# A change to a kernel

A Trainium2 kernel in raw Bass. Each change is traced through the code before it is run; then its result is given, and at the end why.

## The inputs

From the reference program:

~~~python
D_MODEL = 1024
BATCH = 1
SEQ = 256
DEPTH = 2
GRID_W = 64
HEAD_DIM = 64
ATTN_HEADS = 8
ATTN_KV_HEADS = 2
ATTN_WIDTH = ATTN_HEADS * HEAD_DIM
KV_WIDTH = ATTN_KV_HEADS * HEAD_DIM
HY_HEADS = 4
HY_WIDTH = HY_HEADS * HEAD_DIM
HY_ORDER = 2
FN_GROUPS = 4
FN_WIDTH = FN_GROUPS * HEAD_DIM
D_MIX = ATTN_WIDTH + HY_WIDTH + FN_WIDTH
HY_PROJ = (HY_ORDER + 1) * HY_WIDTH
IN_COLS = ATTN_WIDTH + 2 * KV_WIDTH + HY_PROJ + FN_WIDTH
Q_BLOCK = 128
ROPE_THETA = 10000.0
SHORT_CONV = 3
HY_BANDS = 8
HY_POS_FEATS = 1 + 2 * HY_BANDS
HY_FILTER_WIDTH = 64
HY_FILTERS = HY_ORDER * 2 * HY_WIDTH
HY_FAST_DECAY_PCT = 0.3
HY_SLOW_DECAY_PCT = 1.5
HY_DECAY_TARGET = 1e-2
PEER_KEYS = 128
PEER_EXPERTS = PEER_KEYS * PEER_KEYS
PEER_HEADS = 8
PEER_DK = 256
PEER_TOPK = 16
PEER_TOKEN_BLOCK = 128
EPS = 1e-6
kernel_name = 'hybrid_attn_hyena_fnet_peer_encoder'
_drawn_inputs = setup_inputs
def setup_inputs(seed: int = 0) -> dict:
    key = jax.random.key(seed)
    ks = jax.random.split(key, 32)
    def nrm(k, shape, scale):
        return jax.random.normal(k, shape, jnp.float32) * scale
    def gain(k, shape):
        return 1.0 + 0.02 * jax.random.normal(k, shape, jnp.float32)
    return {
        'x': nrm(ks[0], (BATCH, SEQ, D_MODEL), 1.0),
        'norm1_g': gain(ks[1], (DEPTH, D_MODEL)),
        'w_in': nrm(ks[2], (DEPTH, D_MODEL, IN_COLS), D_MODEL ** -0.5),
        'q_norm_g': gain(ks[3], (DEPTH, HEAD_DIM)),
        'k_norm_g': gain(ks[4], (DEPTH, HEAD_DIM)),
        'hy_conv_w': nrm(ks[5], (DEPTH, SHORT_CONV, HY_PROJ), SHORT_CONV ** -0.5),
        'hy_conv_b': nrm(ks[6], (DEPTH, HY_PROJ), 0.02),
        'hy_w1': nrm(ks[7], (DEPTH, HY_POS_FEATS, HY_FILTER_WIDTH), HY_POS_FEATS ** -0.5),
        'hy_b1': nrm(ks[8], (DEPTH, HY_FILTER_WIDTH), 0.02),
        'hy_freq1': gain(ks[9], (DEPTH, HY_FILTER_WIDTH)),
        'hy_w2': nrm(ks[10], (DEPTH, HY_FILTER_WIDTH, HY_FILTER_WIDTH), HY_FILTER_WIDTH ** -0.5),
        'hy_b2': nrm(ks[11], (DEPTH, HY_FILTER_WIDTH), 0.02),
        'hy_freq2': gain(ks[12], (DEPTH, HY_FILTER_WIDTH)),
        'hy_w3': nrm(ks[13], (DEPTH, HY_FILTER_WIDTH, HY_FILTERS), HY_FILTER_WIDTH ** -0.5),
        'hy_bias': nrm(ks[14], (DEPTH, HY_ORDER, HY_WIDTH), 0.1),
        'fn_w': nrm(ks[15], (DEPTH, FN_GROUPS, HEAD_DIM, HEAD_DIM), HEAD_DIM ** -0.5),
        'fn_b': nrm(ks[16], (DEPTH, FN_WIDTH), 0.02),
        'mix_norm_g': gain(ks[17], (DEPTH, D_MIX)),
        'w_out': nrm(ks[18], (DEPTH, D_MIX, D_MODEL), D_MIX ** -0.5),
        'norm2_g': gain(ks[19], (DEPTH, D_MODEL)),
        'peer_w_query': nrm(ks[20], (DEPTH, D_MODEL, PEER_HEADS * PEER_DK), D_MODEL ** -0.5),
        'peer_sub_keys': nrm(ks[21], (DEPTH, 2, PEER_HEADS, PEER_KEYS, PEER_DK // 2), (PEER_DK // 2) ** -0.5),
        'peer_u': nrm(ks[22], (DEPTH, PEER_EXPERTS, D_MODEL), D_MODEL ** -0.5),
        'peer_v': nrm(ks[23], (DEPTH, PEER_EXPERTS, D_MODEL), PEER_HEADS ** -0.5),
        'final_g': gain(ks[24], (D_MODEL,)),
    }
def setup_inputs(seed=0):
    import zlib
    import numpy as np
    out = dict(_drawn_inputs(seed))
    spreads = {}
    factors = {'hy_freq2': 2.676, 'final_g': 2.815}
    for name, (base, spread) in spreads.items():
        noise = np.random.default_rng([zlib.crc32(name.encode()), seed]).standard_normal(out[name].shape)
        drawn = base * np.exp(spread * noise) if base else spread * noise
        out[name] = __import__('jax').numpy.asarray(drawn.astype(out[name].dtype))
    for name, factor in factors.items():
        out[name] = (out[name] * factor).astype(out[name].dtype)
    return out
~~~

## The kernel

This version passes the check below. Parts that the changes do not touch are left out, as marked.

~~~python
from contextlib import ExitStack
import concourse.bass as bass
from concourse import mybir
ALU = mybir.AluOpType
ACT = mybir.ActivationFunctionType
AX = mybir.AxisListType
F32 = mybir.dt.float32
F32R = mybir.dt.float32r
U32 = mybir.dt.uint32
P = 128
DEPTH = 2
SEQ = 256
D = 1024
TB = SEQ // P
DT = D // P
HEAD = 64
HEADS, KV_HEADS = 8, 2
A_W, KV_W, HY_W, FN_W = 512, 128, 256, 256
QKV = A_W + 2 * KV_W
# ... lines 20 to 24 left out
EPS = 1e-6
# ... lines 26 to 34 left out
KC = {"ident": 0, "iota": 128, "ones": 256, "cos": 384, "sin": 512, "neg_half": 640, "not_first": 641, "iota16": 642}
# ... lines 36 to 44 left out
PROBS_T, MIXED_SQ = 9984, 0
Y_SPEC, PROD = 8960, 19712
SPEC = 14592
ROPE_TAB = 17152
XN = 19712
PROBS = (6912, 7936, ROPE_TAB, ROPE_TAB + 1024)
P_QKV, P_T, FN_U = 21760, 23296, 24844
CONV, Z_T, ROPE, QN = 25356, 26892, 27404, 28684
Q_T, K_T, FN_P = 29964, 30988, 31500
# ... lines 54 to 57 left out
B0, A0, O0, Q0, U0, V0, TILES = 0, 8, 16, 24, 40, 168, 296
OUT_ORDER = (6, 7, 0, 1, 2, 3, 4, 5)
EARLY = 40
GATE0, GROUPS = 48, 64
GATE1 = GATE0 + GROUPS
LO_POOL = 2 * (O0 + 8) + 2 * EARLY + 2 * GROUPS
# ... lines 64 to 70 stand in the diff
class Signal:
    def __init__(self, sem, per_layer):
        self.sem, self.per_layer = sem, per_layer
def at(signal, layer, count):
    return signal.sem, layer * signal.per_layer + count
def hybrid_encoder(nc, x_in, w_proj, sub_keys, tab_u, tab_v, pvec, pmat, gain_qk, kconst, cfilter,
                   cdft, final_g, out):
    with ExitStack() as ctx:
        def sb(name, shape, dt=F32):
            return ctx.enter_context(nc.sbuf_tensor(name, shape, dt))
        def sig(name, per_layer):
            return Signal(ctx.enter_context(nc.semaphore(name)), per_layer)
# ... lines 83 to 95 left out
        small = sb("small", [P, 192])
        dist_abs = sb("dist_abs", [P, 4, P])
        sums = sb("sums", [P, 2, 2, SEQ])
        ps = ctx.enter_context(nc.psum_tensor("ps", [P, 8, 512], F32))
# ... lines 100 to 106 left out
        ident = kc[:, KC["ident"]:KC["ident"] + P]
# ... lines 108 to 111 left out
        neg_half = kc[:, KC["neg_half"]:KC["neg_half"] + 1]
        iota16 = kc[:, KC["iota16"]:KC["iota16"] + TOPK]
        def par(name, i=0, rows=P):
            return pv[0:rows, PV[name] + i:PV[name] + i + 1]
        ss = small[:, 0:2]
        rinv = small[:, 2:4]
        ss20 = small[:, 4:24]
        r20 = small[:, 24:44]
        mx, nmx, rs, rrs = (small[:, c:c + 16] for c in range(128, 192, 16))
# ... lines 121 to 124 left out
        ms20 = small[:, 106:126]
# ... lines 126 to 141 left out
        def mat(name):
            return dft[:, CD[name]:CD[name] + 512].rearrange("p (b f) -> p b f", b=TB)
        xn = area(XN, 2048).rearrange("p (b d) -> p b d", b=TB)
        p_qkv = area(P_QKV, TB * QKV).rearrange("p (b n) -> p b n", b=TB)
        p_t = area(P_T, 6 * 258).rearrange("p (k t) -> p k t", k=6)
        fn_u = area(FN_U, 512).rearrange("p (k t) -> p k t", k=2)
# ... lines 148 to 153 left out
        rope = area(ROPE, 1280)
        rot = onef[:, 0:1280]
        gqk = area(GAIN_QK, 640)
        cos_g = area(ROPE_TAB, 1280).rearrange("p (b n) -> p b n", b=TB)
        sin_g = area(ROPE_TAB + 1280, 1280).rearrange("p (b n) -> p b n", b=TB)
        k_twice = picksf[:, 0:512].rearrange("p (b g e d) -> p b g e d", b=TB, g=2, e=2)
        q_t = area(Q_T, 1024).rearrange("p (k t) -> p k t", k=4)
        k_t = area(K_T, 512).rearrange("p (k t) -> p k t", k=2)
        probs = [area(start, 1024).rearrange("p (s k) -> p s k", s=4) for start in PROBS]
        probs_t = area(PROBS_T, 4096).rearrange("p (u b s q) -> p u b s q", u=4, b=TB, s=4)
        fn_p = area(FN_P, 1024).rearrange("p (b q m c) -> p b q m c", b=TB, q=2, m=2)
# ... lines 165 to 194 left out
        half_used = sig("half_used", 2 * TILES)
# ... lines 196 to 208 left out
        rope_tab_done = sig("rope_tab_done", 1)
# ... lines 210 to 218 left out
        chan_done = sig("chan_done", 4)
        qkv_done = sig("qkv_done", TB)
        qk_sq = sig("qk_sq", 4)
# ... lines 222 to 226 left out
        y_ready = sig("y_ready", 2)
        hyena_done = sig("hyena_done", 2)
        fn1_ready = sig("fn1_ready", 2)
# ... lines 230 to 238 stand in the diff
        att_ready = sig("att_ready", 4)
        max_done = sig("max_done", 4)
        exp_done = sig("exp_done", 4)
        probs_done = sig("probs_done", 4)
        pT_ready = sig("pT_ready", 4)
        pT_act = sig("pT_act", 4)
        pT_dve = sig("pT_dve", 4)
        attn_ready = sig("attn_ready", 4)
        attn_sq = sig("attn_sq", TB)
        mix_hi = sig("mix_hi", 4)
        mix_lo = sig("mix_lo", 4)
# ... lines 250 to 418 left out
        def _(pe):
            mm, tr = nc.tensor.matmul, nc.tensor.transpose
            pe.wait_ge(const_in.sem, 16)
            for l in range(DEPTH):
# ... lines 423 to 470 left out
                def channels(k):
                    for h in range(2):
                        in_halves(A0 + k, h)
                        for c in range(4 * h, 4 * h + 4):
                            bank = ps[:, c // 2, (c % 2) * 256:(c % 2) * 256 + 256]
                            col = slice((c % 4) * P, (c % 4 + 1) * P)
                            hi, lo = half(tab_hi, A0 + k, h)[:, col], half(tab_lo, A0 + k, h)[:, col]
                            mm(bank, hi, x_lo[:, k, :], start=(k == 0 and c % 2 == 0), stop=False,
                               skip_group_check=True)
                            mm(bank, hi, x_hi[:, k, :], start=False, stop=False, skip_group_check=True)
                            last = mm(bank, lo, x_hi[:, k, :], start=False, stop=(k == DT - 1), skip_group_check=True)
                        last.then_inc(half_used.sem, 1)
# ... lines 483 to 524 left out
                else:
# ... lines 526 to 537 left out
                    for k in range(DT):
                        qkv(k)
# ... lines 540 to 562 stand in the diff
                    else:
                        pe.wait_ge(*at(hyena_done, l, 1))
                    for b in range(TB):
                        for c in range(2):
                            last = tr(ps[:, 0, b * 256 + c * P:b * 256 + (c + 1) * P],
                                      conv[:, c, b * P:(b + 1) * P], ident)
                    last.then_inc(zT_ready.sem, 1)
# ... lines 570 to 575 stand in the diff
                                last = mm(ps[:, 1 + n, f * 256:(f + 1) * 256], mat(name)[:, b, f * P:(f + 1) * P],
                                          z_t[:, b, :], start=(b == 0), stop=(b == 1))
                    last.then_inc(u_spec_ready.sem, 1)
                def hyena_inverse(o):
                    pe.wait_ge(*at(y_spec_done, l, o + 1))
                    for c in range(2):
                        for n, name in enumerate(("icos", "isin")):
                            for f in range(2):
                                last = mm(ps[:, 0, c * 256:(c + 1) * 256], y_spec[:, n, f, c * P:(c + 1) * P],
# ... lines 585 to 591 stand in the diff
                                      fn_m[:, :, q, :], start=True, stop=True)
# ... lines 593 to 640 stand in the diff
                            last = mm(ps[:, bank, b:b + 1], mixed_sq[:, c, b * P:(b + 1) * P], ones[:, 0:1],
                                      start=(c == c0), stop=(c == c1 - 1))
                    last.then_inc(group_ready.sem, 1)
                def output_tile(n, banks, before=None):
                    c, first, final = OUT_ORDER[n], n in (0, 2), n in (1, 5)
                    for h, b in ((h, b) for h in range(2) for b in range(TB)):
# ... lines 647 to 656 left out
                        if b == 1:
                            last.then_inc(half_used.sem, 1)
                def output_last():
                    for b in range(TB):
                        tok = slice(b * P, (b + 1) * P)
                        for n in (6, 7):
                            c = OUT_ORDER[n]
                            for h in range(2):
                                if b == 0:
                                    in_halves(O0 + n, h)
                                if n == 6 and HYENA_BANKS[b][h] == HYENA_SUMS:
# ... lines 668 to 670 left out
                                mm(bank, x_hi[:, c, tok], lo, start=(n == 6), stop=False, skip_group_check=True)
                                mm(bank, x_hi[:, c, tok], hi, start=False, stop=False, skip_group_check=True)
                                last = mm(bank, x_lo[:, c, tok], hi, start=False, stop=(n == 7), skip_group_check=True)
                                if b == 1:
# ... lines 675 to 708 stand in the diff
                pe.wait_ge(*at(out_added, l, 4))
                pe.wait_ge(*at(hyena_sq, l, 1))
                group_sums(4, 6, HYENA_SUMS)
                pe.wait_ge(*at(mix_lo, l, 4))
# ... lines 713 to 716 left out
                for n in range(16):
                    part, k = n // 8, n % 8
                    pe.wait_ge(*at(h_hi, l, DT + k + 1))
                    pe.wait_ge(*at(h_lo, l, DT + (DT if part else k + 1)))
                    for h in range(2):
# ... lines 722 to 731 left out
                        last.then_inc(half_used.sem, 1)
# ... lines 733 to 860 left out
        def _(act):
            fn = nc.scalar.activation
            act.wait_ge(table_kept.sem, 1)
            fn(small[:, 125:126], small[:, 124:125], ACT.Square)
            for l in range(DEPTH):
                def upper(n, h, width=512):
                    if n >= 2:
                        act.wait_ge(*at(half_used, l, 2 * n - 2 if n in (A0, A0 + 1) else 2 * n + h - 3))
                    if h == 0:
                        act.wait_ge(*at(raw_in[n % 4], l, 16 * (n // 4 + 1)))
                    fn(half(tab_hi, n, h, width), half(raw, n, h, width), ACT.Copy).then_inc(hi_done.sem, 1)
                def square_sums():
                    for b in range(TB):
                        act.wait_ge(*at(layer_done, l, b + 1))
                        fn(x_lo[:, b * 4:(b + 1) * 4, :], x[:, b, :].rearrange("p (k t) -> p k t", k=4), ACT.Square,
                           accum_out=ss[:, b:b + 1]).then_inc(sq_sum.sem, 1)
                def transposed_upper(gain, ready, first):
                    for k in range(DT):
                        if k % 2 == 0:
                            act.wait_ge(*at(xT_ready, l, ready + k // 2 + 1))
                        fn(x_hi[:, k, :], ps[:, first + k // 2, (k % 2) * 256:(k % 2) * 256 + 256], ACT.Copy,
                           scale=par(gain, k)).then_inc(h_hi.sem, 1)
# ... lines 883 to 889 left out
                def sine(m, n):
                    act.wait_ge(*at(sine_arg, m, n + 1))
                    fn((f_h1, f_h2)[n], arg, ACT.Sin).then_inc(sine_done.sem, 1)
                def filter_squares(m, b):
                    act.wait_ge(*at(filt_done, m, b + 1))
                    fn(filt_sq[:, b, :, :, :], filt[:, b, :, :, :], ACT.Square).then_inc(filt_sq_done.sem, 1)
                def filter_root(m, bank):
                    act.wait_ge(*at(f_norm_ready, m, 1))
                    fn(f_rn, ps[:, bank, :], ACT.Sqrt, bias=EPS).then_inc(f_root_done.sem, 1)
# ... lines 899 to 907 left out
                            filter_root(l, 2)
                for n in (8, 9):
# ... lines 910 to 955 stand in the diff
                       ACT.Copy).then_inc(pT_act.sem, 1)
                def attention_out(b):
                    act.wait_ge(*at(attn_ready, l, 2 * b + 2))
                    fn(mixed_sq[:, 0:4, b * P:(b + 1) * P], ps[:, 3, :].rearrange("p (k q) -> p k q", k=4),
                       ACT.Square).then_inc(attn_sq.sem, 1)
                    for k in range(4):
                        last = fn(x_hi[:, k, b * P:(b + 1) * P], ps[:, 3, k * P:(k + 1) * P], ACT.Copy,
                                  scale=par("gm", k))
                    last.then_inc(mix_hi.sem, 1)
# ... lines 965 to 996 stand in the diff
                act.wait_ge(*at(hyena_done, l, 2))
                fn(mixed_sq[:, 4:6, :], conv[:, 0:2, :], ACT.Square).then_inc(hyena_sq.sem, 1)
                for q in range(2):
                    last = fn(x_hi[:, 4 + q, :], conv[:, q, :], ACT.Copy, scale=par("gm", 4 + q))
# ... lines 1001 to 1006 left out
                act.wait_ge(*at(half_used, l, 2 * Q0))
                for b in range(TB):
                    act.wait_ge(*at(out_added, l, 8 + 2 * b + 2))
                    fn(x_lo[:, b * 4:(b + 1) * 4, :], x[:, b, :].rearrange("p (k t) -> p k t", k=4), ACT.Square,
                       accum_out=ss[:, b:b + 1]).then_inc(sq_sum.sem, 1)
# ... lines 1012 to 1017 left out
                for g in range(4):
                    fn(query_t[:, 2 * g:2 * g + 2, :], ps[:, g, :].rearrange("p (k t) -> p k t", k=2),
                       ACT.Copy).then_inc(query_act.sem, 1)
# ... lines 1021 to 1138 left out
            for n in range(2 * TB):
                act.wait_ge(last_added.sem, n + 1)
                fn(x_lo[:, 2 * n:2 * n + 2, :], x[:, n // 2, (n % 2) * 512:(n % 2 + 1) * 512]
                   .rearrange("p (k t) -> p k t", k=2), ACT.Square, scale=D ** -0.5,
                   accum_out=ss20[:, n:n + 1]).then_inc(last_sq.sem, 1)
        @block.gpsimd
        def _(pool):
            tt = nc.gpsimd.tensor_tensor
            pool.wait_ge(const_in.sem, 16)
            for l in range(DEPTH):
# ... lines 1149 to 1151 left out
                def lower(n, h, width=512):
                    if n >= 2:
                        pool.wait_ge(*at(half_used, l, 2 * n - 2 if n in (A0, A0 + 1) else 2 * n + h - 3))
# ... lines 1155 to 1169 left out
                for n in range(B0, B0 + DT):
                    if l == 0 and n >= B0 + 2:
                        if n == B0 + 2:
                            pool.wait_ge(*at(gqk_in, l, 16))
                        last = rope_tables(l, (n - B0 - 2) // 3, (n - B0 - 2) % 3)
                        if n == B0 + 7:
                            last.then_inc(rope_tab_done.sem, 1)
                    lower(n, 0, 384)
                    lower(n, 1, 384)
# ... lines 1179 to 1184 stand in the diff
                inverse_root(2, r6[:, 4:6], ms6[:, 4:6], 2)
                for n in range(O0 + 2, Q0):
                    if n == O0 + 4:
# ... lines 1188 to 1193 left out
                def u_lower(i):
                    for s in range(4):
                        for h in range(2):
                            pool.wait_ge(*at(half_used, l, i * 8 + 2 * (U0 + s) + h - 3))
# ... lines 1198 to 1208 left out
                set_ones(CAND, P * SEQ).then_inc(unit_set.sem, 1)
                nc.gpsimd.memset(area(GATE0 * SEQ, UNIT_A - GATE0 * SEQ), 1.0).then_inc(unit_set.sem, 1)
# ... lines 1211 to 1224 left out
        def _(dve):
# ... lines 1226 to 1232 left out
            for l in range(DEPTH):
                def link(ins):
                    count[0] += 1
                    ins.then_inc(dve_step.sem, 1)
                    dve.wait_ge(dve_step.sem, count[0])
# ... lines 1238 to 1311 left out
                else:
# ... lines 1313 to 1317 left out
                    filter_spectrum(4, 4)
                    transposed_lower("g1", 0, 0, 2, DT)
                v.memset(p_t[:, :, 0:1], 0.0)
# ... lines 1321 to 1327 stand in the diff
                    for tap in (1, 2):
                        for c in range(c0, c0 + 2):
                            last = v.scalar_tensor_tensor(conv[:, c, :], p_t[:, c, tap:tap + 256], par("cw", 6 * tap + c),
                                                          conv[:, c, :], ALU.mult, ALU.add)
                        if tap == 1:
                            link(last)
                    last.then_inc(conv_done.sem, 1)
                def hyena_multiply(o):
                    dve.wait_ge(*at(u_spec_ready, l, o + 1))
                    re = ps[:, 1, :].rearrange("p (k c) -> p k c", k=2)
                    im = ps[:, 2, :].rearrange("p (k c) -> p k c", k=2)
                    v.tensor_tensor(prod[:, 0, :, :], re, spec[:, 0:2, o, :], ALU.mult)
                    v.tensor_tensor(prod[:, 1, :, :], im, spec[:, 2:4, o, :], ALU.mult)
                    v.tensor_tensor(prod[:, 2, :, :], re, spec[:, 2:4, o, :], ALU.mult)
                    v.tensor_tensor(prod[:, 3, 0, :], im[:, 0, :], spec[:, 4, o, :], ALU.mult)
                    link(v.tensor_tensor(prod[:, 3, 1, :], im[:, 1, :], spec[:, 1, o, :], ALU.mult))
                    v.tensor_tensor(y_spec[:, 0, :, :], prod[:, 0, :, :], prod[:, 1, :, :], ALU.subtract)
                    v.tensor_tensor(y_spec[:, 1, :, :], prod[:, 2, :, :], prod[:, 3, :, :], ALU.add)\
                        .then_inc(y_spec_done.sem, 1)
                def hyena_gate(o):
# ... lines 1348 to 1353 left out
                    link(last)
                    v.tensor_tensor(conv[:, 0:2, :], prod[:, 0, :, :], conv[:, 2 + 2 * o:4 + 2 * o, :], ALU.mult)\
                        .then_inc(hyena_done.sem, 1)
                def softmax_max(u):
                    g = u % 2
                    dve.wait_ge(*at(att_ready, l, u + 1))
                    link(v.tensor_reduce(mx[:, 4 * u:4 * u + 4],
# ... lines 1361 to 1367 stand in the diff
                    dve.wait_ge(*at(exp_done, l, u + 1))
                    link(v.reciprocal(rrs[:, 4 * u:4 * u + 4], rs[:, 4 * u:4 * u + 4]))
                    v.tensor_tensor(probs[u], probs[u],
                                    rrs[:, 4 * u:4 * u + 4].rearrange("p (s a) -> p s a", a=1)
                                    .broadcast_to([P, 4, 256]), ALU.mult).then_inc(probs_done.sem, 1)
                def probs_transposed(u):
                    dve.wait_ge(*at(pT_ready, l, u + 1))
                    v.tensor_copy(probs_t[:, u, 1, :, :],
                                  ps[:, UNIT_BANKS[u] + 1, :].rearrange("p (s q) -> p s q", q=P))\
                        .then_inc(pT_dve.sem, 1)
                def mixed_lower(n, parts):
                    dve.wait_ge(*at(mix_hi, l, n))
                    for k, tok, src in parts:
                        last = v.scalar_tensor_tensor(x_lo[:, k, tok], src, par("gm", k),
                                                      x_hi[:, k, tok].bitcast(F32), ALU.mult, ALU.subtract)
                    last.then_inc(mix_lo.sem, 1)
                def attention_lower(n, b):
                    mixed_lower(n, [(k, slice(b * P, (b + 1) * P), ps[:, 3, k * P:(k + 1) * P]) for k in range(4)])
                def lower(n, h):
                    dve.wait_ge(*at(half_used, l, 2 * n + h - 3))
# ... lines 1388 to 1390 left out
                def group_mean(n, g, width, bank):
                    dve.wait_ge(*at(group_ready, l, n))
                    v.tensor_scalar(ms6[:, 2 * g:2 * g + 2], ps[:, bank, 0:2], 1.0 / width, EPS, ALU.mult,
                                    ALU.add).then_inc(mean_sq.sem, 1)
                def add_group(n, g, banks):
                    dve.wait_ge(*(at(out_first, l, 1) if n == 2 else at(half_used, l, 2 * (O0 + (2, 6)[n]))))
# ... lines 1397 to 1399 left out
                    for b in range(TB):
                        for h in range(2):
                            if n == 2 and b == 1:
                                dve.wait_ge(*at(half_used, l, 2 * Q0 - 1 + h))
                            v.scalar_tensor_tensor(x[:, b, h * 512:(h + 1) * 512], ps[:, banks[b][h], :],
# ... lines 1405 to 1473 stand in the diff
                lower(Q0, 0)
                lower(Q0, 1)
                add_group(2, 1, HYENA_BANKS)
                def block_mean(b):
                    dve.wait_ge(*at(sq_sum, l, 3 + b))
                    v.tensor_scalar(ms[:, b:b + 1], ss[:, b:b + 1], 1.0 / D, EPS, ALU.mult, ALU.add).then_inc(mean_sq.sem, 1)
# ... lines 1480 to 1493 left out
                dve.wait_ge(*at(half_used, l, 2 * U0))
# ... lines 1495 to 1518 left out
                for b in range(TB):
                    side = v_top[:, b, :, :].rearrange("p (h s) n -> p h s n", s=2)
# ... lines 1521 to 1740 left out
    sin = np.stack([-np.sin(ang), np.sin(ang)], axis=2).reshape(TB, P, 64)
# ... lines 1742 to 1828 left out
~~~

## The check

Each version is built for the chip and then run in the instruction-level simulator with its race detector on. The run must end, and the outputs must be finite and agree with the reference within bounds. A version can fail by a data race, a semaphore race, a deadlock, NaN or inf, wrong values, a read of memory that it has not written, or a refusal by the build. The simulator fills memory that was never written with NaN and refuses most reads of bytes that still belong to an earlier tile.

## Change 1, to the kernel above

~~~diff
--- before.py
+++ after.py
@@ -64,7 +64,7 @@
 LO_DVE = 2 * TILES - LO_POOL
 UNIT_BANKS = (4, 6, 4, 6)
 FNET_BANKS, ATTN_BANKS, HYENA_BANKS = ((4, 5), (6, 7)), ((1, 2), (3, 0)), ((4, 5), (6, 7))
-FNET_SUMS, ATTN_SUMS, HYENA_SUMS = 7, 2, 7
+FNET_SUMS, ATTN_SUMS, HYENA_SUMS = 7, 3, 7
 PARAM_MATS, PARAM_PIECES, DFT_PIECES = 2, 5, 6
 FOLLOWING = 1 + PARAM_PIECES + DFT_PIECES + 1
 FILTER0, FILTER1 = 16, 24
@@ -230,9 +230,10 @@
         fn1_done = sig("fn1_done", 2)
         fn2_ready = sig("fn2_ready", 1)
         fn2_done = sig("fn2_done", 1)
-        qk_mean = sig("qk_mean", TB)
+        qk_mean = sig("qk_mean", TB + 1)
         qk_root = sig("qk_root", 1)
-        rope_done = sig("rope_done", 1)
+        rope_done = sig("rope_done", 2)
+        sines_done = sig("sines_done", 2)
         k_twice_done = sig("k_twice_done", 1)
         qkT_ready = sig("qkT_ready", 3)
         qkT_done = sig("qkT_done", 3)
@@ -540,23 +541,24 @@
                 pe.wait_ge(*at(spec_done, l, 5))
                 pe.wait_ge(*at(fn_m_done, l, 1))
                 pe.wait_ge(*at(h_lo, l, DT))
-                for k in range(DT - 1):
-                    channels(k)
-                pe.wait_ge(*at(qkv_done, l, TB))
-                pe.wait_ge(*at(rope_done, l, 1))
-                rope4 = rope.rearrange("p (b h d) -> p b h d", b=TB, h=10)
-                for g in range(3):
-                    if g == 2:
-                        pe.wait_ge(*at(k_twice_done, l, 1))
+                def keys_transposed():
+                    pe.wait_ge(*at(qkv_done, l, TB))
+                    pe.wait_ge(*at(k_twice_done, l, 1))
                     for k in range(2):
                         for b in range(TB):
-                            if g < 2:
-                                src = rope4[:, b, 4 * g + 2 * k:4 * g + 2 * k + 2, :].rearrange("p h d -> p (h d)")
-                            else:
-                                src = k_twice[:, b, k, :, :].rearrange("p e d -> p (e d)")
-                            last = tr(ps[:, 4 + g, k * 256 + b * P:k * 256 + (b + 1) * P], src, ident)
+                            last = tr(ps[:, 7, k * 256 + b * P:k * 256 + (b + 1) * P],
+                                      k_twice[:, b, k, :, :].rearrange("p e d -> p (e d)"), ident)
                     last.then_inc(qkT_ready.sem, 1)
-                channels(DT - 1)
+                def queries_transposed():
+                    pe.wait_ge(*at(rope_done, l, 2))
+                    rope4 = rope.rearrange("p (b h d) -> p b h d", b=TB, h=10)
+                    for g in range(2):
+                        for k in range(2):
+                            for b in range(TB):
+                                last = tr(ps[:, 4 + g, k * 256 + b * P:k * 256 + (b + 1) * P],
+                                          rope4[:, b, 4 * g + 2 * k:4 * g + 2 * k + 2, :].rearrange("p h d -> p (h d)"),
+                                          ident)
+                        last.then_inc(qkT_ready.sem, 1)
                 def hyena_transposes(o):
                     if o == 0:
                         pe.wait_ge(*at(conv_done, l, 1))
@@ -570,6 +572,7 @@
                 def hyena_forward(o):
                     pe.wait_ge(*at(zT_done, l, o + 1))
                     pe.wait_ge(*(at(y_spec_done, l, 1) if o else at(fn1_done, l, 2)))
+                    pe.wait_ge(*at(chan_done, l, 4))
                     for n, name in enumerate(("cos", "sin")):
                         for f in range(2):
                             for b in range(TB):
@@ -585,7 +588,7 @@
                                           mat(name)[:, f, :], start=(n + f == 0), stop=(n + f == 2))
                     last.then_inc(y_ready.sem, 1)
                 def fnet_channels():
-                    pe.wait_ge(*at(chan_done, l, 4))
+                    pe.wait_ge(*at(chan_done, l, 2))
                     for b in range(TB):
                         for q in range(2):
                             last = mm(ps[:, 3 - b, q * 256:(q + 1) * 256], fn_u[:, q, b * P:(b + 1) * P],
@@ -593,48 +596,54 @@
                         last.then_inc(fn1_ready.sem, 1)
                 def fnet_positions():
                     pe.wait_ge(*at(fn1_done, l, 2))
-                    pe.wait_ge(*at(mix_lo, l, 1))
-                    pe.wait_ge(*at(attn_sq, l, 1))
+                    pe.wait_ge(*at(pT_act, l, 3))
+                    pe.wait_ge(*at(pT_dve, l, 3))
                     for q in range(2):
                         for b in range(TB):
                             for n, name in enumerate(("fc", "fs")):
-                                last = mm(ps[:, 3, q * 256:(q + 1) * 256], fn_p[:, b, q, n, :], mat(name)[:, b, :],
+                                last = mm(ps[:, 4, q * 256:(q + 1) * 256], fn_p[:, b, q, n, :], mat(name)[:, b, :],
                                           start=(b + n == 0), stop=(b + n == 2))
                     last.then_inc(fn2_ready.sem, 1)
-                def attention_scores(u):
-                    if u == 0:
-                        pe.wait_ge(*at(qkT_done, l, 3))
+                def attention_scores(b):
+                    pe.wait_ge(*at(qkT_done, l, 3))
+                    if b:
+                        pe.wait_ge(*at(exp_done, l, 2))
+                    for s in range(4):
+                        for side in range(2):
+                            base = 64 * side
+                            last = mm(ps[:, UNIT_BANKS[2 * b + side] + s // 2, (s % 2) * 256:(s % 2) * 256 + 256],
+                                      q_t[base:base + 64, s, b * P:(b + 1) * P], k_t[base:base + 64, s // 2, :],
+                                      start=True, stop=True)
+                            if s == 3:
+                                last.then_inc(att_ready.sem, 1)
+                def attention_transposes(u):
+                    pe.wait_ge(*at(probs_done, l, u + 1))
+                    pe.wait_ge(*at(exp_done, l, u % 2 + 3))
                     if u >= 2:
                         pe.wait_ge(*at(pT_act, l, u - 1))
                         pe.wait_ge(*at(pT_dve, l, u - 1))
-                    b, base = u // 2, 64 * (u % 2)
-                    for s in range(4):
-                        last = mm(ps[:, UNIT_BANKS[u] + s // 2, (s % 2) * 256:(s % 2) * 256 + 256],
-                                  q_t[base:base + 64, s, b * P:(b + 1) * P], k_t[base:base + 64, s // 2, :],
-                                  start=True, stop=True)
-                    last.then_inc(att_ready.sem, 1)
-                def attention_transposes(u):
-                    pe.wait_ge(*at(probs_done, l, u + 1))
                     for kb in range(TB):
                         for s in range(4):
                             last = tr(ps[:, UNIT_BANKS[u] + kb, s * P:(s + 1) * P],
                                       probs[u][:, s, kb * P:(kb + 1) * P], ident)
                     last.then_inc(pT_ready.sem, 1)
-                def attention_values(u):
-                    pe.wait_ge(*at(pT_act, l, u + 1))
-                    pe.wait_ge(*at(pT_dve, l, u + 1))
-                    b, base = u // 2, 64 * (u % 2)
-                    if u == 0:
-                        pe.wait_ge(*at(fn1_done, l, 2))
-                    if u == 2:
-                        pe.wait_ge(*at(fn2_done, l, 1))
+                def attention_values(b):
+                    pe.wait_ge(*at(pT_act, l, 2 * b + 2))
+                    pe.wait_ge(*at(pT_dve, l, 2 * b + 2))
+                    if b:
+                        pe.wait_ge(*at(attn_sq, l, 1))
+                        pe.wait_ge(*at(mix_lo, l, 1))
+                    else:
+                        pe.wait_ge(*at(fn1_done, l, 1))
                     for s in range(4):
                         v_col = A_W + KV_W + (s // 2) * HEAD
                         for kb in range(TB):
-                            last = mm(ps[base:base + 64, 3, s * P:(s + 1) * P],
-                                      p_qkv[:, kb, v_col:v_col + HEAD], probs_t[:, u, kb, s, :],
-                                      start=(kb == 0), stop=(kb == 1))
-                    last.then_inc(attn_ready.sem, 1)
+                            for side in range(2):
+                                last = mm(ps[64 * side:64 * side + 64, 3, s * P:(s + 1) * P],
+                                          p_qkv[:, kb, v_col:v_col + HEAD], probs_t[:, 2 * b + side, kb, s, :],
+                                          start=(kb == 0), stop=(kb == 1))
+                                if s == 3 and kb == 1:
+                                    last.then_inc(attn_ready.sem, 1)
                 def group_sums(c0, c1, bank):
                     for b in range(TB):
                         for c in range(c0, c1):
@@ -675,34 +684,41 @@
                                     last.then_inc(half_used.sem, 1)
                         if b == 0:
                             last.then_inc(out_first.sem, 1)
+                for k in range(3):
+                    channels(k)
+                keys_transposed()
+                queries_transposed()
+                channels(3)
                 attention_scores(0)
+                channels(4)
+                channels(5)
                 attention_scores(1)
-                fnet_channels()
-                hyena_transposes(0)
-                hyena_forward(0)
+                channels(6)
+                channels(7)
                 attention_transposes(0)
                 attention_transposes(1)
+                fnet_channels()
                 attention_values(0)
-                attention_scores(2)
-                attention_values(1)
-                attention_scores(3)
-                hyena_inverse(0)
-                fnet_positions()
-                hyena_transposes(1)
+                hyena_transposes(0)
                 attention_transposes(2)
                 attention_transposes(3)
-                hyena_forward(1)
-                attention_values(2)
-                attention_values(3)
+                hyena_forward(0)
+                fnet_positions()
+                hyena_inverse(0)
+                pe.wait_ge(*at(pT_act, l, 4))
+                pe.wait_ge(*at(pT_dve, l, 4))
                 pe.wait_ge(*at(fnet_sq, l, 1))
                 group_sums(6, 8, FNET_SUMS)
                 pe.wait_ge(*at(mix_lo, l, 2))
                 output_tile(0, FNET_BANKS, {FNET_SUMS: ((mean_sq, 2),)})
-                hyena_inverse(1)
+                hyena_transposes(1)
+                attention_values(1)
+                hyena_forward(1)
                 output_tile(1, FNET_BANKS)
                 pe.wait_ge(*at(attn_sq, l, 2))
+                pe.wait_ge(*at(mix_lo, l, 3))
                 group_sums(0, 4, ATTN_SUMS)
-                pe.wait_ge(*at(mix_lo, l, 3))
+                hyena_inverse(1)
                 output_tile(2, ATTN_BANKS, {ATTN_SUMS: ((mean_sq, 3),), 0: ((hyena_done, 2),)})
                 for n in range(3, 6):
                     output_tile(n, ATTN_BANKS)
@@ -910,46 +926,58 @@
                     upper(n, 0)
                     upper(n, 1)
                 act.wait_ge(*at(half_used, l, 2 * (B0 + DT)))
-                for n, cols in enumerate((384, 256, 384, 256)):
-                    start = (n // 2) * 640 + (n % 2) * 384
-                    fn(rope[:, start:start + cols], ps[:, 4 + n, 0:cols], ACT.Square).then_inc(qk_sq.sem, 1)
-                upper(10, 0)
-                upper(10, 1)
-                act.wait_ge(*at(qk_mean, l, 2))
-                fn(r20, ss20, ACT.Sqrt, scale=1.0 / HEAD, bias=EPS).then_inc(qk_root.sem, 1)
-                for n in (11, 12, 13):
+                for h, b in ((1, 0), (1, 1), (0, 0), (0, 1)):
+                    if (h, b) == (0, 0):
+                        act.wait_ge(*at(sines_done, l, 1))
+                    start, cols = b * 640 + h * 384, (384, 256)[h]
+                    fn(rope[:, start:start + cols], ps[:, 4 + 2 * b + h, 0:cols], ACT.Square).then_inc(qk_sq.sem, 1)
+                fn(small[:, 45:46], neg_half, ACT.Exp)
+                for n in (10, 11):
                     upper(n, 0)
                     upper(n, 1)
                 act.wait_ge(*at(rope_done, l, 1))
+                act.wait_ge(*at(qk_root, l, 1))
                 for b in range(TB):
-                    last = fn(k_twice[:, b, :, :, :],
-                              rope[:, b * 640 + 512:(b + 1) * 640].rearrange("p (g a d) -> p g a d", g=2, a=1)
-                              .broadcast_to([P, 2, 2, HEAD]), ACT.Copy)
+                    for g in range(KV_HEADS):
+                        start = b * 640 + A_W + g * HEAD
+                        last = fn(k_twice[:, b, g, :, :], rope[:, start:start + HEAD].rearrange("p (a d) -> p a d", a=1)
+                                  .broadcast_to([P, 2, HEAD]), ACT.Copy,
+                                  scale=r20[:, 10 * b + HEADS + g:10 * b + HEADS + g + 1])
                 last.then_inc(k_twice_done.sem, 1)
+                upper(12, 0)
+                upper(12, 1)
+                for g, dst in ((3, k_t), (0, q_t[:, 0:2, :]), (1, q_t[:, 2:4, :])):
+                    act.wait_ge(*at(qkT_ready, l, (2, 3, 0, 1)[g]))
+                    fn(dst, ps[:, 4 + g, :].rearrange("p (k t) -> p k t", k=2), ACT.Copy,
+                       scale=1.0 if g == 3 else float(HEAD) ** 0.5).then_inc(qkT_done.sem, 1)
+                upper(13, 0)
+                upper(13, 1)
+                def exponentials(u):
+                    act.wait_ge(*at(max_done, l, u + 1))
+                    for s in range(4):
+                        head = 10 * (u // 2) + 2 * s + u % 2
+                        last = fn(probs[u][:, s, :],
+                                  ps[:, UNIT_BANKS[u] + s // 2, (s % 2) * 256:(s % 2) * 256 + 256], ACT.Exp,
+                                  bias=nmx[:, 4 * u + s:4 * u + s + 1], scale=r20[:, head:head + 1],
+                                  accum_out=rs[:, 4 * u + s:4 * u + s + 1])
+                    last.then_inc(exp_done.sem, 1)
+                exponentials(0)
+                exponentials(1)
                 for n in (14, 15):
                     upper(n, 0)
                     upper(n, 1)
-                for g in range(3):
-                    dst = (q_t[:, 0:2, :], q_t[:, 2:4, :], k_t)[g]
-                    act.wait_ge(*at(qkT_ready, l, g + 1))
-                    fn(dst, ps[:, 4 + g, :].rearrange("p (k t) -> p k t", k=2), ACT.Copy).then_inc(qkT_done.sem, 1)
+                exponentials(2)
+                exponentials(3)
                 act.wait_ge(*at(half_used, l, 2 * (A0 + DT)))
-                for g in range(3):
-                    fn(p_t[:, 2 * g:2 * g + 2, 1:257], ps[:, g, :].rearrange("p (k t) -> p k t", k=2),
-                       ACT.Copy).then_inc(chan_done.sem, 1)
-                fn(fn_u, ps[:, 3, :].rearrange("p (k t) -> p k t", k=2), ACT.Copy).then_inc(chan_done.sem, 1)
+                def channels_taken(g):
+                    if g == 3:
+                        fn(fn_u, ps[:, 3, :].rearrange("p (k t) -> p k t", k=2), ACT.Copy).then_inc(chan_done.sem, 1)
+                    else:
+                        fn(p_t[:, 2 * g:2 * g + 2, 1:257], ps[:, g, :].rearrange("p (k t) -> p k t", k=2),
+                           ACT.Copy).then_inc(chan_done.sem, 1)
                 def z_transposed(o):
                     act.wait_ge(*at(zT_ready, l, o + 1))
                     fn(z_t, ps[:, 0, :].rearrange("p (b c) -> p b c", b=TB), ACT.Copy).then_inc(zT_done.sem, 1)
-                def exponentials(u):
-                    act.wait_ge(*at(max_done, l, u + 1))
-                    g = u % 2
-                    for s in range(4):
-                        last = fn(probs[u][:, s, :],
-                                  ps[:, UNIT_BANKS[u] + s // 2, (s % 2) * 256:(s % 2) * 256 + 256], ACT.Exp,
-                                  bias=nmx[:, 4 * u + s:4 * u + s + 1], scale=HEAD ** -0.5,
-                                  accum_out=rs[:, 4 * u + s:4 * u + s + 1])
-                    last.then_inc(exp_done.sem, 1)
                 def probs_transposed(u):
                     act.wait_ge(*at(pT_ready, l, u + 1))
                     fn(probs_t[:, u, 0, :, :], ps[:, UNIT_BANKS[u], :].rearrange("p (s q) -> p s q", q=P),
@@ -965,32 +993,32 @@
                 def output_upper(n):
                     upper(O0 + n, 0)
                     upper(O0 + n, 1)
-                exponentials(0)
+                channels_taken(3)
+                channels_taken(2)
+                channels_taken(0)
+                probs_transposed(0)
+                probs_transposed(1)
+                channels_taken(1)
                 for b in range(TB):
                     act.wait_ge(*at(fn1_ready, l, b + 1))
                     fn(fn_p[:, b, :, :, :], ps[:, 3 - b, :].rearrange("p (q m c) -> p q m c", q=2, m=2),
                        ACT.Copy).then_inc(fn1_done.sem, 1)
                 z_transposed(0)
-                exponentials(1)
+                probs_transposed(2)
+                attention_out(0)
+                probs_transposed(3)
                 output_upper(0)
-                probs_transposed(0)
-                probs_transposed(1)
-                attention_out(0)
                 output_upper(1)
-                exponentials(2)
-                exponentials(3)
                 act.wait_ge(*at(fn2_ready, l, 1))
                 for q in range(2):
-                    last = fn(fn_u[:, q, :], ps[:, 3, q * 256:(q + 1) * 256], ACT.Identity, bias=par("fb", q))
+                    last = fn(fn_u[:, q, :], ps[:, 4, q * 256:(q + 1) * 256], ACT.Identity, bias=par("fb", q))
                 last.then_inc(fn2_done.sem, 1)
-                z_transposed(1)
                 act.wait_ge(*at(fn2_done, l, 1))
                 for q in range(2):
                     last = fn(x_hi[:, 6 + q, :], fn_u[:, q, :], ACT.Copy, scale=par("gm", 6 + q))
                 last.then_inc(mix_hi.sem, 1)
                 fn(mixed_sq[:, 6:8, :], fn_u, ACT.Square).then_inc(fnet_sq.sem, 1)
-                probs_transposed(2)
-                probs_transposed(3)
+                z_transposed(1)
                 attention_out(1)
                 output_upper(2)
                 output_upper(3)
@@ -1179,6 +1207,9 @@
                 for n in range(A0, A0 + DT):
                     lower(n, 0)
                     lower(n, 1)
+                    if n == A0 + 1:
+                        pool.wait_ge(*at(qk_mean, l, TB + 1))
+                        tt(r20, ms20, neg_half.broadcast_to([P, 20]), ALU.pow).then_inc(qk_root.sem, 1)
                 for n in range(O0, O0 + 2):
                     lower(n, 0)
                     lower(n, 1)
@@ -1321,7 +1352,7 @@
                 link(v.memset(p_t[:, :, 257:258], 0.0))
                 def convolve(pair):
                     c0 = 2 * pair
-                    dve.wait_ge(*at(chan_done, l, pair + 1))
+                    dve.wait_ge(*at(chan_done, l, (3, 4, 2)[pair]))
                     for c in range(c0, c0 + 2):
                         last = v.tensor_scalar(conv[:, c, :], p_t[:, c, 0:256], par("cw", c), par("cb", c), ALU.mult, ALU.add)
                     link(last)
@@ -1361,7 +1392,9 @@
                                          ps[:, UNIT_BANKS[u]:UNIT_BANKS[u] + 2, :]
                                          .rearrange("p k (s n) -> p (k s) n", n=256),
                                          AX.X, ALU.max))
-                    v.tensor_scalar(nmx[:, 4 * u:4 * u + 4], mx[:, 4 * u:4 * u + 4], -HEAD ** -0.5, None, ALU.mult)\
+                    first = 10 * (u // 2) + u % 2
+                    v.scalar_tensor_tensor(nmx[:, 4 * u:4 * u + 4], mx[:, 4 * u:4 * u + 4], -1.0,
+                                           r20[:, first:first + 7:2], ALU.mult, ALU.mult)\
                         .then_inc(max_done.sem, 1)
                 def softmax_scale(u):
                     g = u % 2
@@ -1405,69 +1438,67 @@
                                                    r6[:, 2 * g + b:2 * g + b + 1], x[:, b, h * 512:(h + 1) * 512],
                                                    ALU.mult, ALU.add).then_inc(out_added.sem, 1)
                 rope3 = rope.rearrange("p (b n) -> p b n", b=TB)
+                def sines(n, parts):
+                    for bank, b, first, heads in parts:
+                        start = b * 640 + first * HEAD
+                        dst = rot[:, start:start + heads * HEAD].rearrange("p (h a e d) -> p h a e d", h=heads, a=2, e=2)
+                        src = ps[:, bank, 0:heads * HEAD].rearrange("p (h a e d) -> p h a e d", h=heads, a=2, e=2)
+                        sin = sin_g[:, b, first * HEAD:(first + heads) * HEAD]\
+                            .rearrange("p (h a e d) -> p h a e d", h=heads, a=2, e=2)
+                        for e in range(2):
+                            last = v.tensor_tensor(dst[:, :, :, e, :], src[:, :, :, 1 - e, :], sin[:, :, :, e, :], ALU.mult)
+                    last.then_inc(sines_done.sem, 1)
+                    dve.wait_ge(*at(sines_done, l, n))
+                def turned(parts):
+                    for bank, b, first, heads in parts:
+                        qk = ps[:, bank, 0:heads * HEAD]
+                        last = v.tensor_tensor(qk, qk, cos_g[:, b, first * HEAD:(first + heads) * HEAD], ALU.mult)
+                    link(last)
+                    for bank, b, first, heads in parts:
+                        start = b * 640 + first * HEAD
+                        last = v.tensor_tensor(rope[:, start:start + heads * HEAD], ps[:, bank, 0:heads * HEAD],
+                                               rot[:, start:start + heads * HEAD], ALU.add)
+                    last.then_inc(rope_done.sem, 1)
+                with_keys = [(5 + 2 * b, b, 6, 4) for b in range(TB)]
+                queries = [(4 + 2 * b, b, 0, 6) for b in range(TB)]
+                dve.wait_ge(*at(rope_tab_done, l, 1))
+                dve.wait_ge(*at(half_used, l, 2 * (B0 + DT)))
+                sines(1, queries)
+                dve.wait_ge(*at(qk_sq, l, 2))
                 for b in range(TB):
-                    dve.wait_ge(*at(qk_sq, l, 2 * b + 2))
+                    v.tensor_copy(p_qkv[:, b, A_W + KV_W:QKV], ps[:, 5 + 2 * b, 256:384]).then_inc(qkv_done.sem, 1)
+                sines(2, with_keys)
+                dve.wait_ge(*at(qk_sq, l, 4))
+                for b in range(TB):
                     v.tensor_reduce(ss20[:, 10 * b:10 * b + 10], rope3[:, b, :].rearrange("p (n d) -> p n d", d=HEAD),
                                     AX.X, ALU.add).then_inc(qk_mean.sem, 1)
-                for b in range(TB):
-                    v.tensor_copy(p_qkv[:, b, A_W + KV_W:QKV], ps[:, 5 + 2 * b, 256:384]).then_inc(qkv_done.sem, 1)
-                dve.wait_ge(*at(qk_mean, l, 2))
-                v.tensor_scalar(ms20, ss20, 1.0 / HEAD, EPS, ALU.mult, ALU.add)
+                dve.wait_ge(*at(qk_mean, l, TB))
+                v.tensor_scalar(ms20, ss20, HEAD * EPS, None, ALU.add).then_inc(qk_mean.sem, 1)
+                turned(with_keys)
+                turned(queries)
                 dve.wait_ge(*at(qk_root, l, 1))
-                link(v.reciprocal(r20, r20))
-                link(v.tensor_tensor(ss20, r20, r20, ALU.mult))
-                link(v.scalar_tensor_tensor(ss20, ss20, -0.5, ms20, ALU.mult, ALU.mult))
-                link(v.scalar_tensor_tensor(r20, ss20, 1.5, r20, ALU.add, ALU.mult))
-                parts = [(4 + 2 * b + h, b, (0, 6)[h], (6, 4)[h]) for b in range(TB) for h in range(2)]
-                for bank, b, first, heads in parts:
-                    qk = ps[:, bank, 0:heads * HEAD].rearrange("p (h d) -> p h d", d=HEAD)
-                    last = v.tensor_tensor(qk, qk, r20[:, b * 10 + first:b * 10 + first + heads]
-                                           .rearrange("p (h a) -> p h a", a=1).broadcast_to([P, heads, HEAD]), ALU.mult)
-                link(last)
-                dve.wait_ge(*at(rope_tab_done, l, 1))
-                for bank, b, first, heads in parts:
-                    start = b * 640 + first * HEAD
-                    dst = rot[:, start:start + heads * HEAD].rearrange("p (h a e d) -> p h a e d", h=heads, a=2, e=2)
-                    src = ps[:, bank, 0:heads * HEAD].rearrange("p (h a e d) -> p h a e d", h=heads, a=2, e=2)
-                    sines = sin_g[:, b, first * HEAD:(first + heads) * HEAD]\
-                        .rearrange("p (h a e d) -> p h a e d", h=heads, a=2, e=2)
-                    for e in range(2):
-                        last = v.tensor_tensor(dst[:, :, :, e, :], src[:, :, :, 1 - e, :], sines[:, :, :, e, :], ALU.mult)
-                link(last)
-                for bank, b, first, heads in parts:
-                    qk = ps[:, bank, 0:heads * HEAD]
-                    last = v.tensor_tensor(qk, qk, cos_g[:, b, first * HEAD:(first + heads) * HEAD], ALU.mult)
-                link(last)
-                for bank, b, first, heads in parts:
-                    start = b * 640 + first * HEAD
-                    last = v.tensor_tensor(rope[:, start:start + heads * HEAD], ps[:, bank, 0:heads * HEAD],
-                                           rot[:, start:start + heads * HEAD], ALU.add)
-                last.then_inc(rope_done.sem, 1)
-                convolve(0)
-                softmax_max(0)
-                softmax_max(1)
-                softmax_scale(0)
-                softmax_scale(1)
-                convolve(1)
+                for u in range(4):
+                    softmax_max(u)
+                    if u % 2:
+                        softmax_scale(u - 1)
+                        softmax_scale(u)
                 probs_transposed(0)
                 probs_transposed(1)
+                convolve(0)
+                convolve(1)
+                probs_transposed(2)
+                probs_transposed(3)
+                attention_lower(1, 0)
                 hyena_multiply(0)
                 convolve(2)
-                softmax_max(2)
-                softmax_max(3)
-                attention_lower(1, 0)
-                softmax_scale(2)
+                mixed_lower(2, [(6 + q, slice(0, SEQ), fn_u[:, q, :]) for q in range(2)])
                 hyena_gate(0)
-                softmax_scale(3)
-                mixed_lower(2, [(6 + q, slice(0, SEQ), fn_u[:, q, :]) for q in range(2)])
-                probs_transposed(2)
-                probs_transposed(3)
-                hyena_multiply(1)
                 group_mean(1, 2, FN_W, FNET_SUMS)
                 attention_lower(3, 1)
+                hyena_multiply(1)
+                group_mean(2, 0, A_W, ATTN_SUMS)
+                add_group(0, 2, FNET_BANKS)
                 hyena_gate(1)
-                add_group(0, 2, FNET_BANKS)
-                group_mean(2, 0, A_W, ATTN_SUMS)
                 mixed_lower(4, [(4 + q, slice(0, SEQ), conv[:, q, :]) for q in range(2)])
                 add_group(1, 0, ATTN_BANKS)
                 group_mean(3, 1, HY_W, HYENA_SUMS)
~~~

### Trace

1. Hunks in order.
- `ATTN_SUMS` 2 to 3.
- Signals: `qk_mean` 3 per layer, `rope_done` 2, new `sines_done` 2.
- PE: key transposes to bank 7, query transposes to banks 4, 5; `hyena_forward` gains `chan_done` 4; `fnet_channels` waits `chan_done` 2; `fnet_positions` moves to bank 4; scores and values take a block b and alternate two sides; new call order.
- ACT: squares in order banks 5, 7, 4, 6; a dummy Exp; `k_twice` scaled by `r20`; copies of banks 7, 4, 5; Exp with scale `r20`; `channels_taken` order 3, 2, 0, 1.
- Pool: `r20 = pow(ms20, neg_half)`, increments `qk_root`.
- DVE: `convolve` waits (3, 4, 2); `nmx` uses `r20`; `sines`, `turned`; new order.

2. Counts per layer. `qk_mean`: two reduces plus one add give 3. `rope_done`: two `turned` calls, 2. `sines_done`: 2. `qkT_ready`: bank 7, then 4, then 5; ACT waits `(2, 3, 0, 1)[g]` = 1, 2, 3 for g = 3, 0, 1, matching. `att_ready` and `attn_ready`: two per call, 4. `chan_done`: 1 = `fn_u` (bank 3), 2 = bank 2, 3 = bank 0, 4 = bank 1. `convolve(0)` reads `p_t` 0:2 (bank 0, count 3), pair 1 bank 1 (4), pair 2 bank 2 (2). All agree.

3. Banks 4 to 7 in the rope phase: do ACT and DVE share a bank? DVE `sines(1)` reads 4, 6 while ACT squares 5, 7. ACT waits `sines_done` 1 before 4, 6. DVE waits `qk_sq` 2 before touching 5, 7. `turned` writes PSUM after `qk_sq` 4. The `rope` overwrite follows the reduces through `qk_mean` TB. PE writes bank 7 after `k_twice_done`, which follows `rope_done` 1; banks 4, 5 after `rope_done` 2. Separated throughout.

4. Deadlock around `half_used`? `upper(n, h)` needs `2n + h - 3`. `upper(12, 1)` needs 22, reached after `channels(2)` (16 + 6). `upper(13, 1)` needs 24, after `channels(3)`. `channels(3)` needs `upper(11)`, done early. `upper(14)`, `upper(15)` need 26 and 28, from `channels(4)`, `channels(5)`, issued before scores(1), which waits `exp_done` 2; ACT does exponentials 0, 1 before `upper(14)`. Pool reaches `pow` after `lower(A0 + 1)`, needing 16 and `qk_mean` 3. No cycle here.

5. Scores, PE row tiles. `base = 64 * side`, so side 0 uses rows 0:64 and side 1 rows 64:128. The Trainium skill (PSUM) states that writes from different row tiles into one bank collide and that queue order does not separate them. Side 0 writes `UNIT_BANKS[2b] + s // 2` = 4, 5; side 1 writes 6, 7. Each bank sees one row tile only, for both b. Values use column tiles in bank 3, partitions 0:64 and 64:128, disjoint quadrants, so the interleaved `start` flags leave each other's bits alone.

6. Banks 4 to 7 in attention. scores(0) waits `qkT_done` 3, covering ACT's copies. scores(1) waits `exp_done` 2, which follows `max_done` 2. transposes(0) into 4, 5 waits `exp_done` 3 (unit 2's readers); transposes(1) into 6, 7 waits 4. transposes(2), (3) wait the pT counts of units 0, 1. `fnet_positions` into bank 4 waits `pT_act`/`pT_dve` 3. `group_sums(6, 8, 7)` waits count 4. `output_tile(0)` follows `fnet_sq`, which follows `fn2_done`. Closed by those waits and, for the sums in bank 7, by `mean_sq` 2 in `output_tile(0)`.

7. Bank 3 and bank 0. `fnet_channels` waits `chan_done` 2, both banks 3, 2 read. values(0) waits `fn1_done` 1, the copy of bank 3 - 0 = 3. values(1) waits `attn_sq` 1 and `mix_lo` 1. `group_sums(0, 4, 3)` waits `attn_sq` 2, `mix_lo` 3. In `attention_out`, ACT reads and DVE `attention_lower` reads are ordered by `mix_hi`. `hyena_transposes(0)` writes bank 0, which ACT reads in `channels_taken(0)`; its printed wait is `conv_done` 1, and `convolve(0)` waits `chan_done` 3. Ordered. `hyena_forward(0)` into 1, 2 waits `chan_done` 4 and `fn1_done` 2.

8. SBUF overlaps. `probs[2]`, `probs[3]` lie at `ROPE_TAB`; exponentials 2, 3 follow `max_done` on DVE, behind `rope_done` 2 through PE. `probs_t` spans 9984 to 14080, `y_spec` starts at 8960 with 1024 words, ending at 9984. `p_qkv` values are written once. `mixed_sq` at 0 is squared in `attention_out(0)` after `attn_ready` 2. `conv` 0:2 is overwritten in `hyena_gate(0)` after the transposes. `fn_u` overwritten by ACT after `fn2_ready`, long after `fnet_channels` read it. `x_hi`/`x_lo` as read by `channels(7)`: `attention_out(0)` writes `x_hi` after `attn_ready`, later on PE in order.

9. `r20` hand-off. Pool writes it; ACT waits `qk_root` 1 before `k_twice`; DVE waits `qk_root` 1 before `softmax_max`. `r20[:, first:first + 7:2]` gives 4 heads: u = 0 indices 0, 2, 4, 6; u = 3 indices 11, 13, 15, 17; ACT `head` = 10·(u//2) + 2s + u%2 matches. Next layer's write follows `qk_mean` 3 of that layer. `mean_sq` order: FNET, ATTN, HYENA; `output_tile` waits 2 and 3 fit a count with one earlier increment.

10. Arithmetic. `r20` = (ss + 64·eps)^-0.5 = rsqrt(mean + eps)/8. The reference logit is q·k·rq·rk/8, with rq = 8·r20q, rk = 8·r20k, giving 8·r20q·r20k·q·k. The kernel has q times 8, k times r20k, scale r20q: equal. Gains sit in the rope tables and commute with the per-head scale. r20 is positive, so the max is preserved. In scores the partitions are query tokens of block b = u//2, matching `r20` rows.

11. Operands. Pool `pow` reads SBUF only; the lines defining `inverse_root` are left out, and the Trainium skill does not say whether `pow` exists there. Exp with pointer scale, pointer bias and accumulator is a form the skill's ScalarE page lists. The dummy Exp reads `neg_half` on ACT, whose printed first wait is `table_kept`; ACT has already read `par` and waited on data derived from `kc` through PE, so the constant has landed. `small[:, 45:46]` lies past `r20` (24:44); the names on lines 121 to 124 are left out. `q_t`, `k_t` dtype is not printed.

12. Late order. `hyena_inverse(1)` writes bank 0 after `y_spec_done` 2, which follows `zT_done` 2 through forward(1). `output_tile(2)` writes banks 1, 2, 3, 0: 1, 2 were read by `hyena_multiply(1)`, covered by `y_spec_done` 2; bank 3 by `mean_sq` 3; bank 0 by `hyena_done` 2. DVE: `add_group(0)` needs `output_tile(1)`, issued earlier; `hyena_gate(1)` needs inverse(1), issued before tile 2. `hyena_transposes(1)` waits `hyena_done` 1, DVE gate(0) comes after `mixed_lower(2)`, fed by ACT before `z_transposed(1)`. `output_upper(1)` needs `half_used` 32, from `channels(7)`. No cycle.

13. Weighing. No certain fault appears. The riskiest new access is transposes(0) overwriting banks 4, 5 holding unit 2's scores, closed by `pe.wait_ge(*at(exp_done, l, u % 2 + 3))`. Residual risk lies in unseen aliases (`k_twice`, `rot`, `small[:, 45:46]`). The forecast is a pass.

Verdict before the run: it passes the check (chance of passing: 66 in 100).

### Result

The version passed the check. It also gave the right result on a Trainium2 chip.

## Why change 1 passed

A near version failed with a data race:

~~~text
PsumBankConflict: PSUM bank conflict (core 0): DVE READ(ps) and the earlier Activation READ(ps) both use PSUM bank 5, partitions 0-31, and nothing orders them: the earlier instruction is Activation instruction #38 and engine DVE is only synchronized with Activation instructions through #32.
Prior Instruction I-6360 : ACT Activation out=[dt.float32@work_set+27788:[[32768, 128], [1, 256]]] in=[dt.float32@ps_set+2560:[[4096, 128], [1, 256]], 0, 1, 0] func=ActivationFunctionType.Square  update:S[qk_sq]++1
[cut]
~~~

From that version to this one (the hunks that bear on the fault; one other is left out):

~~~diff
--- before.py
+++ after.py
@@ -234,4 +234,5 @@
         qk_root = sig("qk_root", 1)
         rope_done = sig("rope_done", 2)
+        sines_done = sig("sines_done", 2)
         k_twice_done = sig("k_twice_done", 1)
         qkT_ready = sig("qkT_ready", 3)
@@ -926,7 +927,9 @@
                     upper(n, 1)
                 act.wait_ge(*at(half_used, l, 2 * (B0 + DT)))
-                for n, cols in enumerate((384, 256, 384, 256)):
-                    start = (n // 2) * 640 + (n % 2) * 384
-                    fn(rope[:, start:start + cols], ps[:, 4 + n, 0:cols], ACT.Square).then_inc(qk_sq.sem, 1)
+                for h, b in ((1, 0), (1, 1), (0, 0), (0, 1)):
+                    if (h, b) == (0, 0):
+                        act.wait_ge(*at(sines_done, l, 1))
+                    start, cols = b * 640 + h * 384, (384, 256)[h]
+                    fn(rope[:, start:start + cols], ps[:, 4 + 2 * b + h, 0:cols], ACT.Square).then_inc(qk_sq.sem, 1)
                 fn(small[:, 45:46], neg_half, ACT.Exp)
                 for n in (10, 11):
@@ -1436,8 +1439,5 @@
                                                    ALU.mult, ALU.add).then_inc(out_added.sem, 1)
                 rope3 = rope.rearrange("p (b n) -> p b n", b=TB)
-                dve.wait_ge(*at(half_used, l, 2 * (B0 + DT)))
-                for b in range(TB):
-                    v.tensor_copy(p_qkv[:, b, A_W + KV_W:QKV], ps[:, 5 + 2 * b, 256:384]).then_inc(qkv_done.sem, 1)
-                def sines(parts):
+                def sines(n, parts):
                     for bank, b, first, heads in parts:
                         start = b * 640 + first * HEAD
@@ -1448,5 +1448,6 @@
                         for e in range(2):
                             last = v.tensor_tensor(dst[:, :, :, e, :], src[:, :, :, 1 - e, :], sin[:, :, :, e, :], ALU.mult)
-                    link(last)
+                    last.then_inc(sines_done.sem, 1)
+                    dve.wait_ge(*at(sines_done, l, n))
                 def turned(parts):
                     for bank, b, first, heads in parts:
@@ -1462,7 +1463,12 @@
                 queries = [(4 + 2 * b, b, 0, 6) for b in range(TB)]
                 dve.wait_ge(*at(rope_tab_done, l, 1))
-                sines(with_keys)
+                dve.wait_ge(*at(half_used, l, 2 * (B0 + DT)))
+                sines(1, queries)
+                dve.wait_ge(*at(qk_sq, l, 2))
                 for b in range(TB):
-                    dve.wait_ge(*at(qk_sq, l, 2 * b + 2))
+                    v.tensor_copy(p_qkv[:, b, A_W + KV_W:QKV], ps[:, 5 + 2 * b, 256:384]).then_inc(qkv_done.sem, 1)
+                sines(2, with_keys)
+                dve.wait_ge(*at(qk_sq, l, 4))
+                for b in range(TB):
                     v.tensor_reduce(ss20[:, 10 * b:10 * b + 10], rope3[:, b, :].rearrange("p (n d) -> p n d", d=HEAD),
                                     AX.X, ALU.add).then_inc(qk_mean.sem, 1)
~~~

The tight place is the rope phase, where ScalarE and VectorE both read banks 4 to 7. The Trainium skill's page "PSUM — Partial Sum Buffer" states the rule: two engines on one bank and quadrant at once collide, even read against read on disjoint columns. The message enforces the same rule.

The message's prior instruction is the Square of bank 5: offset 2560 = 5 × 512, output 27788 = `ROPE` + 384. The DVE reader is cut off. It is likely `v.tensor_copy(p_qkv[...], ps[:, 5 + 2 * b, 256:384])` at b = 0, which in the near version followed only `half_used`, the same wait ACT used. `sines(with_keys)` also read banks 5 and 7 before any `qk_sq` wait.

This version crosses the order. ACT squares 5, 7 while `sines(1, queries)` reads 4, 6. `dve.wait_ge(*at(qk_sq, l, 2))` holds the copy and `sines(2, with_keys)` until both squares finish. `act.wait_ge(*at(sines_done, l, 1))` holds the squares of 4, 6 until DVE leaves them. `qk_sq` 4 precedes `turned`. In the original kernel the same copy stood behind `qk_sq` waits reaching 4. Dropping only the `sines_done` wait was not run.

The trace in hindsight. Step 3 decided it: it named the `qk_sq` 2 and `sines_done` 1 waits. The near version had no `sines_done`, and its `qk_sq` 2 wait stood only after the copy and `sines(with_keys)`. Step 13 ranked the transposes into banks 4, 5 as riskiest; the failing run points to the rope phase instead.

Steps resting on left-out lines or a guess: step 8 (`y_spec` taken as 1024 words), step 9 (one earlier `mean_sq` increment), step 10 (gains inside the rope tables), step 11 (ordering of the `neg_half` read, the owner of `small[:, 45:46]`). The pass settles those and the aliases of `k_twice` and `rot` for the check; the chip result shows Pool's `pow` gives right values on these inputs.

To carry over. When a VectorE read of PSUM is moved earlier, list per bank which ScalarE instructions can run at the same time, reads included. Two engines released by the same producer wait are not ordered by it, so each bank and quadrant they share needs an order between them, such as a wait of one engine on the other, direct or through a third engine.
